# A change to a kernel

A Trainium2 kernel in raw Bass. Each change is traced through the code before it is run; then its result is given, and at the end why.

## The inputs

From the reference program:

~~~python
D_MODEL = 1024
BATCH = 1
SEQ = 256
DEPTH = 2
HEAD_DIM = 64
ATTN_SCALE = HEAD_DIM ** -0.5
ROPE_THETA = 10000.0
Q_BLOCK = 128
NEG_INF = -1e30
NORM_EPS = 1e-6
A_HEADS = D_MODEL // (4 * HEAD_DIM)
A_KV_HEADS = max(1, A_HEADS // 2)
A_WINDOW = 128
B_HEADS = D_MODEL // (4 * HEAD_DIM)
B_KV_HEADS = 1
CMP_STRIDE = 16
CMP_LEN = 2 * CMP_STRIDE
CMP_HIDDEN = 4 * HEAD_DIM
SLC_LEN = 64
SLC_TOPK = 16
NSA_WINDOW = 512
SLC_FORCED_SCORE = 1e9
C_HEAD_DIM = 128
C_HEADS = D_MODEL // (2 * C_HEAD_DIM)
CONV_WIDTH = 4
GDN_CHUNK = 64
D_FF_RAW = -(-8 * D_MODEL // 3)
D_FF = -(-D_FF_RAW // 256) * 256
A_Q = A_HEADS * HEAD_DIM
A_KV = A_KV_HEADS * HEAD_DIM
B_Q = B_HEADS * HEAD_DIM
B_KV = B_KV_HEADS * HEAD_DIM
B_GATES = 3 * B_HEADS
C_QK = C_HEADS * C_HEAD_DIM
MIX_WIDTH = A_Q + B_Q + C_QK
IN_SPLITS = (A_Q, A_KV, A_KV, B_Q, B_KV, B_KV, B_KV, B_KV, B_KV, B_KV, B_GATES, 3 * C_QK, C_QK, C_HEADS, C_HEADS)
IN_WIDTH = sum(IN_SPLITS)
N_HEADS = 16
A_HEADS_2 = 8
def setup_inputs(seed=0):
    out = dict(first_inputs(seed))
    for name, value in second_inputs(seed + 1).items():
        if name != "x":
            out[name + "_2"] = value
    return out
def setup_inputs(seed=0):
    import zlib
    import numpy as np
    out = dict(_drawn_inputs(seed))
    spreads = {}
    factors = {'attn_sinks': 5.828,
     'cmp_pe_k': 8.0,
     'cmp_pe_v': 3.861,
     'idx_k_norm_2': 3.211,
     'ffn_norm_2': 2.752,
     'conv_b_2': 2.769,
     'final_norm_2': 2.835}
    for name, (base, spread) in spreads.items():
        noise = np.random.default_rng([zlib.crc32(name.encode()), seed]).standard_normal(out[name].shape)
        drawn = base * np.exp(spread * noise) if base else spread * noise
        out[name] = jnp.asarray(drawn.astype(out[name].dtype))
    for name, factor in factors.items():
        out[name] = (out[name] * factor).astype(out[name].dtype)
    return out
~~~

## The kernel

This version passes the check below. Parts that the changes do not touch are left out, as marked.

~~~python
import concourse.bass as bass
from concourse import mybir
from contextlib import ExitStack
F32 = mybir.dt.float32
F32R = mybir.dt.float32r
ALU = mybir.AluOpType
ACT = mybir.ActivationFunctionType
AX = mybir.AxisListType
P = 128
S = 256
QT = S // P
D = 1024
KT = D // P
HD = 64
NG = 4
L1 = 2
DFF = 2816
FT = DFF // P
CH = 512
HALF = KT * CH // 2
AHEAD = 3
ADA_L = 6 * D // CH
ADA = L1 * ADA_L
ADA_FIRST = 2 * D // CH
SLOTS = 3
# ... lines 26 to 36 left out
LEVELS = 7
# ... lines 38 to 55 left out
        self.eng, self.sem, self.n = eng, sem, 0
# ... lines 57 to 64 left out
def hybrid_then_mixture(nc, xT, c, vec1, vec2, consts, dist, table, ada, w_mix, w_tok, w_cmp, w_out, w_gu, w_dn,
                        even_in, even_tail, odd_in, w_o2, w_up2, w_dn2, y, bias_dram,
                        bias_wide):
    phases = {}
# ... lines 69 to 71 left out
    ada_at = []
    KINDS = dict(columns=((2, 4), (1, 2, 3, 4)), tokens=((1, 3), (2, 3)), rows=((1, 3), (2, 3)),
                 down=((1, 2), (2,)), tail=((1, 4), (2, 3, 4)), compress=((), ()))
    def phase(name, kinds, size=HALF, ada_after=()):
        ph = phases[name] = dict(n0=count["chunk"], e0=count["event"], t0=count["tile"], u0=len(halves), chunks=len(kinds),
                                 at=[], kinds=kinds, tile_event=[])
        for j, kind in enumerate(kinds):
            ends, tiles = KINDS[kind]
            e, n = count["event"], count["chunk"]
            ph["at"].append(n)
            halves.extend((n, part, size, e + end) for part, end in enumerate(ends))
            ph["tile_event"].extend(e + t for t in tiles)
            count["event"] += ends[-1] if ends else 1
            chunk_end.append(("event", count["event"]))
            count["chunk"] += 1
            if j in ada_after:
                ada_chunks(1)
        count["tile"] = ph["t0"] + len(ph["tile_event"])
# ... lines 90 to 103 stand in the diff
    for l in range(L1):
# ... lines 105 to 114 stand in the diff
    phase("up0", UP)
    phase("down0", DOWN, FT * P // 2)
    phase("odd", ["columns"] * 4 + ["tokens"] * 2)
# ... lines 118 to 129 stand in the diff
    split_norms = [n for n in range(len(norm_input) - 1) if n != in_place]
    norm_end = [KT * (n + 1 - (n >= in_place)) for n in range(len(norm_input))]
    ctx = ExitStack()
    with ctx:
        def sb(name, shape):
            return ctx.enter_context(nc.sbuf_tensor(name, shape, F32))
        def sem(name):
            return ctx.enter_context(nc.semaphore(name))
        first_byte = (nc.sbuf_base + 31) // 32 * 32
        ring = sb("ring", [P, SLOTS, KT * CH])
        h = sb("h", [P, KT, S])
        mix = sb("mix", [P, KT, S])
        lg = sb("lg", [P, DEPTH, NG, S])
        arena = sb("arena", [P, 23104])
        sizes = dict(ring=4 * SLOTS * KT * CH, h=4 * KT * S, mix=4 * KT * S, lg=4 * DEPTH * NG * S)
        x = sb("x", [P, KT, S])
        v1 = sb("v1", [P, L1, V1W])
# ... lines 147 to 153 stand in the diff
        gain = sb("gain", [P, L1, 2, KT])
        std = sb("std", [P, S])
        rstd = sb("rstd", [P, S])
        sg = sb("sg", [P, 2, S])
        small = sb("small", [P, 176])
        pT = sb("pT", [P, 2, QT, NG * P])
        negm = sb("negm", [P, DEPTH, NG])
        sums = sb("sums", [P, DEPTH, NG])
        esink = sb("esink", [P, DEPTH, NG])
        rec = sb("rec", [P, DEPTH, NG])
        kcT = sb("kcT", [P, N_CMP])
        vc = sb("vc", [N_CMP, HD])
        hid = sb("hid", [P, 2, 2, N_CMP])
# ... lines 167 to 173 left out
        w_lo = split_part("w_lo", "ring", 0, SLOTS, KT * CH)
# ... lines 175 to 177 left out
        w_hi = split_part("w_hi", "arena", 6656, AHEAD, HALF)
        act_lo = split_part("act_lo", "arena", 0, FT, S)
        act_hi = split_part("act_hi", "arena", 12800, FT, S)
        def view(at, *shape):
            size = 1
            for n in shape:
                size *= n
            flat = arena[:, at:at + size]
            if len(shape) == 1:
                return flat
            if len(shape) == 2:
                return flat.rearrange("p (a b) -> p a b", a=shape[0])
            return flat.rearrange("p (a b c) -> p a b c", a=shape[0], b=shape[1])
# ... lines 191 to 199 left out
        act_T = view(0, FT, S)
        cv = view(FT * S, 2, 2, S)
# ... lines 202 to 222 left out
        tab_rows = view(21824, 2, BIAS_W)[0:16]
        rot = view(14336, 7, S)
# ... lines 225 to 232 stand in the diff
        wi = view(6400, QT, 16)
        max8 = view(6432, 8)
        rel = mix[:, :, :].rearrange("p (a s) n -> p a s n", a=2)
        score, work, selm = h[:, 0:2, :], h[:, 2:4, :], h[:, 4:6, :]
        bank = ctx.enter_context(nc.psum_tensor("bank", [P, 8, 512], F32))
# ... lines 238 to 243 left out
        def const(name):
            at, n = CN[name]
            return cn[:, at:at + n]
        ident = const("ident")
        upper = const("upper")
        def over(ap, n):
            return ap.rearrange("p (a m) -> p a m", a=1).to_broadcast([ap.shape[0], n, ap.shape[1]])
        def along(ap, n):
            return ap.rearrange("p (m a) -> p m a", a=1).to_broadcast([ap.shape[0], ap.shape[1], n])
# ... lines 253 to 260 left out
        c_ready = sem("c_ready")
        x_ready = sem("x_ready")
# ... lines 263 to 269 stand in the diff
        std_ready = sem("std_ready")
        hn_ready = sem("hn_ready")
# ... lines 272 to 275 left out
        mix_ready = sem("mix_ready")
# ... lines 277 to 306 left out
        mb_ready = sem("mb_ready")
# ... lines 308 to 411 left out
        def _(sp):
            sp.dma_start(c_in[:, :], c).then_inc(c_loaded, 16)
            def load(n, src, size):
                if n >= SLOTS:
                    kind, value = chunk_end[n - SLOTS]
                    sp.wait_ge(gemm_ready if kind == "event" else acc_ready, value)
                sp.dma_start(ring[:, n % SLOTS, 0:size], src).then_inc(slot_in[n % SLOTS], 16)
            def load_phase(name, src, per_chunk, size):
                ph = phases[name]
                n0, e0, chunks = ph["n0"], ph["e0"], ph["chunks"]
                turns = (chunks - SLOTS) // SLOTS if per_chunk else 0
                for j in range(min(SLOTS, chunks)):
                    load(n0 + j, src[j], size)
                if turns > 1:
                    with sp.Fori(0, turns) as i:
                        for j in range(SLOTS):
                            sp.wait_ge(gemm_ready, i * (SLOTS * per_chunk) + e0 + per_chunk * (j + 1))
                            sp.dma_start(ring[:, (n0 + j) % SLOTS, 0:size].rearrange("p (a n) -> p a n", a=1),
                                         src[bass.ds(i * SLOTS + SLOTS + j, 1)].rearrange("a p n -> p a n"))\
                                .then_inc(slot_in[(n0 + j) % SLOTS], 16)
                    done = SLOTS * (turns + 1)
                else:
                    done = min(SLOTS, chunks)
                for j in range(done, chunks):
                    load(n0 + j, src[j], size)
            full = KT * CH
            def load_ada(m):
                load(ada_at[m], ada[m], full)
            for l in range(L1):
                if l == 0:
                    for dst, src in ((dist_sb[:, :, :], dist), (table_sb[:, :], table)):
                        sp.dma_start(dst, src).then_inc(tables_in, 16)
                    load_ada(0)
                    load_ada(1)
# ... lines 446 to 448 left out
                    for m in range(2, ADA_FIRST):
                        load_ada(m)
                m = ADA_L * l + ADA_FIRST
                for j, at in enumerate(phases[f"in{l}"]["at"]):
                    load(at, w_mix[l][j], full)
# ... lines 454 to 456 left out
                            sp.dma_start(dst, src).then_inc(consts_in, 16)
                    if j in IN_ADA:
# ... lines 459 to 465 stand in the diff
                    sp.wait_ge(tab_out, 16)
                    sp.dma_start(bias_wide, bass.AP(tensor=bias_dram.tensor, offset=0,
# ... lines 468 to 474 stand in the diff
            sp.wait_ge(gemm_freed, phases["even"]["t0"])
# ... lines 476 to 479 left out
            for j in range(SLOTS, phases["even"]["chunks"]):
                load(phases["even"]["n0"] + j, even_in[j], full)
            load(phases["tail"]["n0"], even_tail, KT * TAILW)
            load_phase("o0", w_o2[0], 0, full)
            load_phase("up0", w_up2[0], 4, full)
            load_phase("down0", w_dn2[0], 2, FT * P)
            load_phase("odd", odd_in, 0, full)
            load_phase("o1", w_o2[1], 0, full)
            load_phase("up1", w_up2[1], 4, full)
            load_phase("down1", w_dn2[1], 2, FT * P)
            sp.wait_ge(h_ready, norm_end[-1])
# ... lines 491 to 493 left out
        def _(pe):
# ... lines 495 to 522 left out
            def normalised(first):
                def wait(k):
                    pe.wait_ge(h_ready, first + k + 1)
                return wait
            def mixed(done):
                def wait(k):
                    if k in (0, MIX_EARLY):
                        pe.wait_ge(mix_ready, done + (k > 0))
# ... lines 531 to 563 left out
            def tokens_chunk(name, nn, j):
                for part in range(2):
                    u = phases[name]["u0"] + 2 * nn + part
                    half_in(u)
                    w = split_half(u, CH // 2)
                    for qt in range(QT):
                        if part == 0:
                            tile_free(name, j + qt)
                        last = token_tile(bank[:, (j + qt) % 4, CH // 2 * part:CH // 2 * (part + 1)], w, 0, CH // 2,
# ... lines 573 to 575 left out
            def norm_sums(n):
                for k in range(KT):
                    if k % 2 == 0:
                        pe.wait_ge(sq_ready, 4 * n + k // 2 + 1)
                    last = nc.tensor.matmul(bank[:, 7, 0:S], const("ones"), h[:, k, :],
                                            start=(k == 0), stop=(k == KT - 1))
                last.then_inc(ssq_ready, 1)
            def ada_dots(m):
                chunk_in(ada_at[m])
                w = ring[:, ada_at[m] % SLOTS, :].rearrange("p (k n) -> p k n", k=KT)
                for k in range(KT):
                    rows = slice(32 * (k % 4), 32 * (k % 4) + 32)
                    last = nc.tensor.matmul(bank[rows, ada_bank(m), :], c_wide[:, k, :], w[:, k, :],
                                            start=k < 4, stop=k >= 4, tile_position=(0, 32 * (k % 4)))
                last.then_inc(rows_ready, 1)
            def modulations(m0, m1):
                for m in range(m0, m1):
# ... lines 593 to 604 stand in the diff
                def scores(u):
# ... lines 606 to 663 left out
            def delta_net(l, m_next):
# ... lines 665 to 672 left out
                for j, srcs in enumerate(lists):
                    group(l, 6 + j, srcs)
                pe.wait_ge(gt_copied, 13 * (l + 1))
                for ch in range(NCH):
                    last = nc.tensor.matmul(bank[:, KQ_BANKS[ch // 2], (ch % 2) * S:(ch % 2) * S + S], knT[:, ch, :],
                                            kbqT[:, ch, :, :].rearrange("p a n -> p (a n)"), start=True, stop=True)
# ... lines 679 to 689 stand in the diff
                        for i in range(4):
                            ch = 4 * half + i
                            last = nc.tensor.matmul(bank[:, half, i * P:i * P + P], MbT[:, lv % 2, ch, :],
                                                    X[:, ch, :] if lv else ident, start=True, stop=True)
                        last.then_inc(t1_ready, 1)
                    for half in range(2 if lv else 0):
                        pe.wait_ge(t1_copied, l * 2 * (LEVELS - 1) + 2 * (lv - 1) + half + 1)
                        for i in range(4):
                            ch = 4 * half + i
                            if lv < LEVELS - 1:
                                nc.tensor.matmul(bank[:, 2 + half, i * P:i * P + P], XT[:, ch, :], T1[:, ch, :],
                                                 start=True, stop=True)
                            last = nc.tensor.matmul(bank[:, 4 + half, i * P:i * P + P], T1[:, ch, :], XT[:, ch, :],
                                                    start=True, stop=True)
                        last.then_inc(dx_ready, 1)
                pe.wait_ge(x_upd, (l + 1) * 2 * LEVELS)
# ... lines 706 to 724 left out
                for i in range(GH):
                    nc.tensor.matmul(bank[:, 6, i * P:i * P + P], qdT[:, i, :], st[:, i, :], start=True, stop=False)
# ... lines 727 to 733 stand in the diff
            def projection(name, done, ready=None):
                if ready is None:
# ... lines 736 to 742 stand in the diff
                    for part in range(2):
                        pe.wait_ge(w_lo_ready, split + part)
                        w = split_half(u0 + 2 * j + part, CH // 2)
                        if j + part == 0:
                            pe.wait_ge(gemm_freed, free + 1)
                            first_tiles(w, (hi_T, h_lo), normalised(first))
                            continue
                        for m in range(2):
                            pe.wait_ge(gemm_freed, free + 2 * part + m)
                            channel_tile(bank[:, 2 * part + m, 0:S], w, m * P, (hi_T, h_lo)).then_inc(gemm_ready, 1)
                turns = 11 // SLOTS
                pe.wait_ge(gemm_freed, t0)
                with pe.Fori(0, turns) as i:
# ... lines 756 to 772 stand in the diff
                        if j == 0:
                            pe.wait_ge(hidden_ready, done - (5 if part == 0 else 0))
# ... lines 775 to 777 left out
                        for k in range(FT // 2):
                            kk = FT // 2 * part + k
# ... lines 780 to 785 stand in the diff
            last.then_inc(tab_ready, 1)
            pe.wait_ge(c_ready, 1)
            ada_dots(0)
            ada_dots(1)
            pe.wait_ge(first_in, 16 * 3)
            norm_sums(0)
            ada_dots(2)
            pe.wait_ge(std_ready, 1)
            modulations(0, ADA_FIRST - 1)
            ada_dots(ADA_FIRST - 1)
            modulations(ADA_FIRST - 1, ADA_FIRST)
            n = 0
            for l in range(L1):
                if l:
                    pe.wait_ge(mod_read, 4)
# ... lines 801 to 803 left out
                m = ADA_L * l + ADA_FIRST
                def rotate(j):
                    if 8 <= j < 14:
# ... lines 807 to 810 left out
                        nc.tensor.matmul(bank[:, 4 + t % 2, 0:S], const("rot"), raw[:, t, :], start=True, stop=True)\
# ... lines 812 to 848 left out
                ada_dots(m + 2)
# ... lines 850 to 858 left out
                modulations(m + 2, m + 3)
# ... lines 860 to 862 left out
                attention(f"hybrid{l}", m + 3)
                delta_net(l, m + 4)
# ... lines 865 to 872 stand in the diff
            n += 1
            for l, name in enumerate(("even", "odd")):
                norm_sums(n)
                j = 0
                for nn, kind in enumerate(phases[name]["kinds"]):
# ... lines 878 to 880 left out
                    else:
                        columns_chunk(name, nn, j, (hi_T, h_lo), normalised(norm_end[n] - KT))
                        j += 4
                if l == 0:
# ... lines 885 to 897 left out
                    nc.tensor.matmul(bank[:, 7, 0:S], const("halves"), tmp[:, 0, :], start=True, stop=True)\
# ... lines 899 to 918 left out
                up(f"up{l}", norm_end[n + 1] - KT)
# ... lines 920 to 923 left out
        def _(act):
            ch = Chain(act, act_chain)
            def norm_squares(n):
                ph = phases[norm_input[n]] if norm_input[n] else None
                for j in range(4):
                    if ph:
                        each = (ph["u1"] - ph["u0"]) // 4
# ... lines 931 to 936 stand in the diff
                    nc.scalar.activation(h[:, 2 * j:2 * j + 2, :], x[:, 2 * j:2 * j + 2, :], ACT.Square)\
                        .then_inc(sq_ready, 1)
                act.wait_ge(ssq_ready, n + 1)
                nc.scalar.activation(std[:, :], bank[:, 7, 0:S], ACT.Sqrt, bias=const("eps"), scale=1.0 / D)\
                    .then_inc(std_ready, 1)
                if ph:
                    high(ahead[-1])
            def norm_high(n, shift=None):
                for k in range(KT):
                    act.wait_ge(hn_ready, KT * split_norms.index(n) + k + 1)
                    if shift is None:
# ... lines 948 to 951 left out
            def high(u, turn=None, late_now=False):
                if u >= len(halves) or (u in late and not late_now):
                    return
                n, part, size, _ = halves[u]
                slot, arrived = n % SLOTS, 16 * (n // SLOTS + 1)
                if part == 0:
                    act.wait_ge(slot_in[slot], arrived if turn is None else turn * 16 + arrived)
                if u >= AHEAD:
                    used = halves[u - AHEAD][3]
                    act.wait_ge(gemm_ready, used if turn is None else turn * (4 * SLOTS) + used)
                nc.scalar.activation(w_hi[:, u % AHEAD, 0:size], ring[:, slot, part * size:(part + 1) * size], ACT.Copy)\
                    .then_inc(w_hi_ready, 1)
            def late_high(l, u0, u1):
# ... lines 965 to 971 stand in the diff
            def take(name, j, dst, src, func=ACT.Copy):
                act.wait_ge(gemm_ready, phases[name]["tile_event"][j])
                nc.scalar.activation(dst, src, func).then_inc(gemm_freed, 1)
            def attention(name, before_last=None, after_first=None):
                u0, u1 = stages[name]
                def exps(u):
# ... lines 978 to 982 left out
                    if U["sink"] is not None:
                        last = nc.scalar.activation(esink[:, b, :], esink[:, b, :], ACT.Exp)
                    last.then_inc(exps_done, 1)
                def copy_pt(u):
# ... lines 987 to 989 left out
                    for kt, m in key_tiles(u):
                        last = nc.scalar.activation(pT[0:m, u % 2, kt, :], bank[0:m, 4 + kt, :], ACT.Copy)
# ... lines 992 to 1018 left out
            def decays(l):
                act.wait_ge(g_arg, 4 * l + 3)
                nc.scalar.activation(small[:, 128:144], small[:, 128:144], ACT.Sqrt, bias=const("eps")).then_inc(g_fun, 1)
# ... lines 1022 to 1025 left out
            def delta_net(l, m_next):
# ... lines 1027 to 1030 left out
                for cc in range(2):
                    group(l, 8 + cc, knT[:, GH * cc:GH * cc + GH, :])
# ... lines 1033 to 1049 stand in the diff
                                         bank[:, half, :].rearrange("p (a n) -> p a n", a=4), ACT.Copy)
                nc.scalar.activation(wT, bank[:, 2, :].rearrange("p (a n) -> p a n", a=4), ACT.Copy).then_inc(u_copied, 1)
# ... lines 1052 to 1054 left out
                for cc in range(2):
# ... lines 1056 to 1062 left out
                    nc.scalar.activation(small[:, at], small[:, 144 + GH * cc:148 + GH * cc], ACT.Sqrt,
                                         bias=const("eps"), scale=1.0 / GD).then_inc(o_std, 1)
# ... lines 1065 to 1069 left out
            def conv_silu(l, part):
                act.wait_ge(conv_ready, 3 * l + part + 1)
                nc.scalar.activation(conv[:, 4 * part:4 * part + 4, :], conv[:, 4 * part:4 * part + 4, :], ACT.Silu)\
                    .then_inc(silu_ready, 1)
            def hidden_high(j):
# ... lines 1075 to 1082 stand in the diff
            act.wait_ge(tab_copied, 2)
            act.dma_start(bias_dram.rearrange("a h d -> h a d"), tab_rows[:, :, :]).then_inc(tab_out, 16)
            act.wait_ge(first_in, 16 * 3)
            norm_squares(0)
            for m in range(ADA_FIRST):
                ada_rows(m)
            n = 0
            for l in range(L1):
                m = ADA_L * l + ADA_FIRST
# ... lines 1092 to 1096 left out
                if l == 0:
                    high(0)
                    high(1)
                norm_high(n, mod[:, l, 0:8])
                if l == 0:
                    high(2)
                for i in range(10):
                    for j in (2 * i, 2 * i + 1):
                        take(name, j, raw[:, j, :] if j < 8 else conv_in[:, j - 8, 3:3 + S], bank[:, j % 4, 0:S])
                    high(u0 + i + AHEAD)
# ... lines 1107 to 1139 left out
                def gate_chunk(j, turn=None):
                    step = 0 if turn is None else turn * (4 * SLOTS)
                    chunk = j if turn is None else turn * SLOTS + j
                    for b in range(2):
                        act.wait_ge(gemm_ready, step + ph["e0"] + 4 * j + 2 * b + 1)
                        act.wait_ge(gemm_freed, step + ph["t0"] + 4 * j + 2 * b - 2)
                        nc.scalar.activation(sg[:, b, :], bank[:, 2 * b, 0:S], ACT.Silu).then_inc(sg_ready, 1)
# ... lines 1147 to 1149 left out
                turns = 11 // SLOTS
# ... lines 1151 to 1159 left out
            for l, name in enumerate(("even", "odd")):
# ... lines 1161 to 1165 left out
                for nn, kind in enumerate(phases[name]["kinds"]):
                    if kind == "tokens":
                        half = 0 if nn in (2, 4) else 1
# ... lines 1169 to 1210 left out
                def value_chunk(j, turn=None):
                    step = 0 if turn is None else turn * (4 * SLOTS)
                    chunk = j if turn is None else turn * SLOTS + j
                    def silu(b):
                        act.wait_ge(gemm_freed, step + ph["t0"] + 4 * j + 2 * b + 2)
                        nc.scalar.activation(sg[:, b, :], cv[:, b, 1, :], ACT.Silu).then_inc(sg_ready, 1)
# ... lines 1217 to 1239 left out
        def _(dve):
# ... lines 1241 to 1245 left out
            def normalise_tile(k, scale, out, sig):
                V.scalar_tensor_tensor(out=out[:, k, :], in0=x[:, k, :], scalar=scale[:, k:k + 1], in1=rstd[:, :],
                                       op0=ALU.mult, op1=ALU.mult).then_inc(sig, 1)
# ... lines 1249 to 1252 left out
            def normalise(n, scale, shift=None):
# ... lines 1254 to 1257 left out
                for k in range(KT):
                    dve.wait_ge(h_hi_ready, KT * split_norms.index(n) + k + 1)
# ... lines 1260 to 1269 left out
            def low(u, turn=None):
# ... lines 1271 to 1274 left out
                dve.wait_ge(w_hi_ready, u + 1 if turn is None else turn * (2 * SLOTS) + u + 1)
                V.tensor_tensor(w_lo[:, n % SLOTS, at], ring[:, n % SLOTS, at], w_hi[:, u % AHEAD, 0:size].bitcast(F32),
                                ALU.subtract).then_inc(w_lo_ready, 1)
            def mix_low(done, tiles, cs):
                dve.wait_ge(mix_hi_ready, done)
                V.tensor_tensor(mix_lo[:, tiles, cs], mix[:, tiles, cs], hi_T[:, tiles, cs].bitcast(F32), ALU.subtract)\
                    .then_inc(mix_ready, 1)
# ... lines 1282 to 1343 left out
            def softplus(l):
# ... lines 1345 to 1351 left out
                V.tensor_scalar(ga, ga, 1.0, None, ALU.add).then_inc(g_arg, 1)
# ... lines 1353 to 1357 left out
                V.tensor_copy(gB, along(g, P)).then_inc(g_ready, 1)
# ... lines 1359 to 1378 left out
            def operands(l):
# ... lines 1380 to 1397 left out
                def step6():
                    V.tensor_tensor(qd, qn[:, GH:NCH], along(eg[:, GH:NCH], GD), ALU.mult).then_inc(scaled, 1)
                    dve.wait_ge(scaled, l + 1)
                return [step0, step1, step2, step3, step4, step5, step6]
            def delta_net(l):
# ... lines 1403 to 1409 left out
                if l:
                    dve.wait_ge(mb_ready, l * LEVELS)
                V.tensor_tensor(MbT[:, 0], MT, over(const("levels")[:, 0:P], NCH), ALU.mult).then_inc(mb_ready, 1)
                for lv in range(LEVELS):
                    for half in range(2):
                        hs = slice(4 * half, 4 * half + 4)
                        if lv == 0:
                            dve.wait_ge(mb_ready, l * LEVELS + 1)
                            dve.wait_ge(t1_ready, l * 2 * LEVELS + half + 1)
# ... lines 1419 to 1421 left out
                        else:
                            dve.wait_ge(dx_ready, l * 2 * (LEVELS - 1) + 2 * (lv - 1) + half + 1)
# ... lines 1424 to 1443 left out
                for cc in range(2):
                    cs = slice(cc * P, cc * P + P)
                    dve.wait_ge(mix_hi_ready, 3 * l + cc + 2)
                    V.tensor_tensor(mix_lo[:, 4:8, cs], bank[:, (13 + cc) % 4, :].rearrange("p (a n) -> p a n", a=4),
                                    hi_T[:, 4:8, cs].bitcast(F32), ALU.subtract).then_inc(mix_ready, 1)
            def residual(name, gate):
                ph = phases[name]
                each = 2 if ph["kinds"][0] == "down" else 1
                for k in range(KT):
                    if name == "dn0" and k == KT - 1:
                        dve.wait_ge(mod_ready, ADA_L + ADA_FIRST)
                        modulation(1, 0, ADA_FIRST)
                        norm_gain(1, 0).then_inc(mod_read, 2)
                        dve.wait_ge(mod_read, 4)
# ... lines 1458 to 1494 left out
            dve.wait_ge(c_ready, 1)
            rms(0)
            n = 0
            for l in range(L1):
                if l:
                    ch(V.memset(conv_in[:, :, 0:3], 0.0))
                if l == 0:
                    dve.wait_ge(first_in, 16 * 3)
                    low(0)
                    dve.wait_ge(mod_ready, ADA_FIRST)
                    modulation(0, 0, ADA_FIRST)
                    norm_gain(0, 0).then_inc(mod_read, 1)
                    dve.wait_ge(mod_read, 1)
# ... lines 1508 to 1515 left out
                for t in range(6):
# ... lines 1517 to 1520 left out
                    V.tensor_tensor(rot[:, t, :], tmp[:, 0, :], tmp[:, 1, :], ALU.add).then_inc(rope_done, 1)
# ... lines 1522 to 1561 left out
                dve.wait_ge(mod_ready, m + 6)
                modulation(l, ADA_FIRST, ADA_L - 2)
                ch(norm_gain(l, 1))
                dve.wait_ge(w_lo_ready, phases[f"out{l}"]["u0"] + AHEAD)
# ... lines 1566 to 1568 left out
                def gate_chunk(j, turn=None):
                    step = 0 if turn is None else turn * (4 * SLOTS)
                    tiles = 0 if turn is None else turn * (2 * SLOTS)
                    for b in range(2):
                        dve.wait_ge(sg_ready, tiles + FT * l + 2 * j + b + 1)
# ... lines 1574 to 1582 left out
                turns = 11 // SLOTS
# ... lines 1584 to 1588 left out
                dve.wait_ge(mod_ready, m + 8)
# ... lines 1590 to 1596 left out
            for l, name in enumerate(("even", "odd")):
# ... lines 1598 to 1600 left out
                if l == 0:
                    dve.wait_ge(ki_std, 1)
                    ch(V.reciprocal(rstd[:, :], std[:, :]))
                    V.scalar_tensor_tensor(out=qk2[:, 24, :], in0=qk2[:, 24, :], scalar=const("knorm"), in1=rstd[:, :],
                                           op0=ALU.mult, op1=ALU.mult).then_inc(ki_ready, 1)
# ... lines 1606 to 1628 left out
                if l == 0:
                    dve.wait_ge(w_lo_ready, phases["o0"]["u0"] + AHEAD)
# ... lines 1631 to 1634 left out
                def value_chunk(j, turn=None):
                    step = 0 if turn is None else turn * (4 * SLOTS)
                    tiles = 0 if turn is None else turn * (2 * SLOTS)
                    for b in range(2):
                        dve.wait_ge(cv_ready, tiles + FT * l + 2 * j + b + 1)
                        for tap in (1, 0):
                            shift = 2 - tap
                            for half in range(2):
                                at = 4 * j + 2 * b + half
                                at = slice(at, at + 1) if turn is None else bass.ds(turn * (4 * SLOTS) + at, 1)
                                if tap == 0:
                                    dve.wait_ge(tap_done, step + 2 * FT * l + 4 * j + 2 * b + half + 1)
# ... lines 1647 to 1651 left out
                    for b in range(2):
                        dve.wait_ge(sg_ready, tiles + FT * (L1 + l) + 2 * j + b + 1)
# ... lines 1654 to 1656 left out
                        V.tensor_tensor(act_T[:, at, :], sg[:, b, :].rearrange("p (a n) -> p a n", a=1),
                                        cv[:, b, 0, :].rearrange("p (a n) -> p a n", a=1), ALU.mult).then_inc(act_ready, 1)
# ... lines 1659 to 1663 left out
                for j in range(SLOTS * turns, 11):
# ... lines 1665 to 1667 left out
            normalise_into(n, const("final2"), h, h_ready)
        @block.gpsimd
        def _(pool):
            ch = Chain(pool, pool_chain)
            G = nc.gpsimd
            def attention(name):
                u0, u1 = stages[name]
                for u in range(u0, u1):
# ... lines 1676 to 1678 left out
                    ins = G.tensor_tensor(out, out, along(rec[:, b, :], w), ALU.mult)
                    if U.get("valid") is not None:
                        ch(ins)
                        ins = G.tensor_tensor(out, out, U["valid"], ALU.mult)
                    ins.then_inc(probs_ready, 1)
            def low(u):
                n, part, size, _ = halves[u]
                at = slice(part * size, (part + 1) * size)
# ... lines 1687 to 1702 stand in the diff
                    pool.wait_ge(consts_in, 16 * 2)
                pool.wait_ge(gemm_freed, phases[f"in{l}"]["t0"] + 22)
                z4 = z.rearrange("p c (h n) -> p (c h) n", h=GH)
                G.tensor_tensor(z4, z4, over(vec(l, "gnorm"), NCH), ALU.mult).then_inc(z_scaled, 1)
                pool.wait_ge(mb_ready, l * LEVELS + 1)
                for lv in range(1, LEVELS):
                    if lv >= 2:
                        pool.wait_ge(x_upd, l * 2 * LEVELS + 2 * (lv - 1))
                    lm = const("levels")[:, lv * P:lv * P + P]
# ... lines 1712 to 1720 stand in the diff
            for name in ("even", "odd"):
                attention(name)
def shape_constants():
# ... lines 1724 to 1733 left out
    parts["ones"] = np.ones((P, P))
    parts["halves"] = i // HD == j // HD
    parts["pick"] = np.tile(i % 32 == 0, (1, 2))
    parts["upper"] = i <= j
    parts["levels"] = np.concatenate([(i // (2 * b) == j // (2 * b)) & (i // b % 2 == 0) & (j // b % 2 == 1)
                                      for b in (1 << n for n in range(LEVELS))], axis=1)
# ... lines 1740 to 1761 left out
def kernel(**inputs):
# ... lines 1763 to 1782 left out
    for l in range(L1):
        w = a["w_in"][l]
        aq, bq = w[:, 0:256].reshape(D, 4, HD), w[:, 512:768]
        first = np.concatenate([aq[:, 0], aq[:, 2], aq[:, 1], aq[:, 3], w[:, 256:384], bq, w[:, 896:960], w[:, 1024:1088],
# ... lines 1787 to 1812 left out
    arrays = dict(
        xT=a["x"][0].T.reshape(KT, P, S).transpose(1, 0, 2), c=cols(a["c"][0]),
        vec1=np.stack(vec1, axis=1), vec2=np.stack(vec2, axis=1), consts=consts, dist=dist, table=table,
        ada=np.concatenate([chunks(a["ada_w"][l], CH) for l in range(L1)]), w_mix=np.stack(w_mix), w_tok=np.stack(w_tok),
# ... lines 1817 to 1819 left out
        w_dn=np.stack([chunks(a["w_down"][l], P) for l in range(L1)]),
# ... lines 1821 to 1834 left out
~~~

## The check

Each version is built for the chip and then run in the instruction-level simulator with its race detector on. The run must end, and the outputs must be finite and agree with the reference within bounds. A version can fail by a data race, a semaphore race, a deadlock, NaN or inf, wrong values, a read of memory that it has not written, or a refusal by the build. The simulator fills memory that was never written with NaN and refuses most reads of bytes that still belong to an earlier tile. The race detector takes semaphore waits and drains, with what follows from them, as order. Queue order serves between TensorE's matmuls and transposes, except in the row-tile case below; on another engine it does not order a compute instruction's write after an earlier compute instruction's read, whatever the distance. It also counts as data races, when nothing orders them, two engines on one PSUM bank and 32-partition quadrant, reads included; two matmuls from different row tiles of one tiling mode into one bank and quadrant; and two Pool instructions in which different Q7 cores both read or both write the same 16 partitions, the cores being counted from each operand's start partition. A wait on an engine's compute instruction covers its earlier compute instructions. Most reads of SBUF or PSUM bytes last written under another tensor's name are refused, padding included.

## Change 1, to the kernel above

~~~diff
--- before.py
+++ after.py
@@ -90,14 +90,10 @@
         ph["u1"] = len(halves)
     def ada_chunks(n):
         for _ in range(n):
-            if late_ada(len(ada_at)):
-                ada_at.extend([None] * (2 + ADA_FIRST))
             ada_at.append(count["chunk"])
             chunk_end.append(("sums", len(ada_at)))
             count["chunk"] += 1
-    def late_ada(m):
-        return ADA_L - 2 <= m < ADA_L + ADA_FIRST or m >= ADA - 2
-    NEXT_ADA = (1, 3, 5, 7)
+    NEXT_ADA = (0, 2, 4, 6)
     IN_ADA = (2, 4)
     UP, DOWN, OUT = ["columns"] * 11, ["down"] * 8, ["columns"] * 2
     ada_chunks(ADA_FIRST)
@@ -105,10 +101,10 @@
         phase(f"in{l}", ["columns"] * 5 + ["tokens"], ada_after=IN_ADA)
         phase(f"tok{l}", ["rows"], KT * TOKW // 2)
         phase(f"cmp{l}", ["compress"] * 2)
-        ada_chunks(4)
+        ada_chunks(6)
         phase(f"out{l}", OUT)
         phase(f"gu{l}", UP)
-        phase(f"dn{l}", DOWN, FT * P // 2)
+        phase(f"dn{l}", DOWN, FT * P // 2, ada_after=() if l else NEXT_ADA)
     phase("even", ["columns", "columns", "tokens"] * 2 + ["columns"] * 2)
     phase("tail", ["tail"], KT * TAILW // 2)
     phase("o0", OUT)
@@ -118,12 +114,9 @@
     phase("o1", OUT)
     phase("up1", UP)
     phase("down1", DOWN, FT * P // 2)
-    ada_at.extend([None] * 2)
-    ada_alone = [m for m in range(ADA) if ada_at[m] is None]
-    on_pe = [m for m in range(ADA) if ada_at[m] is not None]
     def ada_bank(m):
         i = m % ADA_L
-        return i + 2 if i < ADA_FIRST else 2 if i == ADA_FIRST + 2 else 6
+        return i + 2 * (m < ADA_L) if i < ADA_FIRST else 2 if i == ADA_FIRST + 2 else 6
     late = [u for l in range(L1) for u in range(phases[f"out{l}"]["u0"], phases[f"out{l}"]["u0"] + AHEAD)]
     norm_input = [None, "out0", "dn0", "out1", "dn1", None, "o0", "down0", "o1", "down1"]
     in_place = 4
@@ -147,7 +140,6 @@
         v2 = sb("v2", [P, 2, V2W])
         cn = sb("cn", [P, CNW])
         c_in = sb("c_in", [P, KT])
-        c_silu = sb("c_silu", [P, KT])
         c_wide = sb("c_wide", [P, KT, 32])
         table_sb = sb("table_sb", [33, 16])
         mod = sb("mod", [P, L1, 48])
@@ -225,8 +217,6 @@
         xpe = view(16384, 2, CMP_PAIRS * N_CMP).rearrange("p a (k n) -> p a k n", k=CMP_PAIRS)
         tmp = sg
         acc = view(18432, 2, CH)
-        ada_late = view(19008, KT, CH)
-        late_sums = pT[:, :, 0, :]
         qk2 = view(0, 25, S)
         vv2 = view(12800, QT, 1024)
         bias2 = view(14912, 2, 16, S)
@@ -263,7 +253,6 @@
         acc_ready = sem("acc_ready")
         rows_ready = sem("rows_ready")
         mod_ready = sem("mod_ready")
-        late_in = sem("late_in")
         mod_read = sem("mod_read")
         sq_ready = sem("sq_ready")
         ssq_ready = sem("ssq_ready")
@@ -459,7 +448,7 @@
                         load_ada(m + IN_ADA.index(j))
                 load(phases[f"tok{l}"]["n0"], w_tok[l], KT * TOKW)
                 load_phase(f"cmp{l}", w_cmp[l], 0, full)
-                for j in range(2, 6):
+                for j in range(2, 8):
                     load_ada(m + j)
                 if l == 0:
                     sp.dma_start(v2[:, :, :], vec2).then_inc(vec2_in, 16)
@@ -468,7 +457,10 @@
                                                     ap=[[BIAS_W, 32], [0, P], [1, BIAS_W]])).then_inc(wide_out, 16)
                 load_phase(f"out{l}", w_out[l], 0, full)
                 load_phase(f"gu{l}", w_gu[l], 4, full)
-                load_phase(f"dn{l}", w_dn[l], 2, FT * P)
+                for j, at in enumerate(phases[f"dn{l}"]["at"]):
+                    load(at, w_dn[l][j], FT * P)
+                    if l == 0 and j in NEXT_ADA:
+                        load_ada(ADA_L + NEXT_ADA.index(j))
             for j in range(SLOTS):
                 load(phases["even"]["n0"] + j, even_in[j], full)
             sp.wait_ge(wide_out, 16)
@@ -593,12 +585,8 @@
                     pe.wait_ge(acc_ready, m + 1)
                     for t in range(4):
                         at = MOD_COL + 4 * m + t
-                        if ada_at[m] is not None:
-                            sums_m, ones = acc[:, m % 2, :], const("pick")[:, 0:1]
-                        else:
-                            sums_m, ones = late_sums[:, m % 2, :], const("ones")[:, 0:1]
-                        last = nc.tensor.matmul(bank[:, 7, at:at + 1], sums_m[:, t * P:t * P + P], ones,
-                                                start=True, stop=True)
+                        last = nc.tensor.matmul(bank[:, 7, at:at + 1], acc[:, m % 2, t * P:t * P + P],
+                                                const("pick")[:, 0:1], start=True, stop=True)
                     last.then_inc(mod_ready, 1)
             def attention(name, m_next=None):
                 u0, u1 = stages[name]
@@ -679,11 +667,12 @@
                     if ch % 2:
                         last.then_inc(kq_ready, 1)
                 for lv in range(LEVELS):
-                    if lv == 3:
-                        modulations(m_next, m_next + 1)
+                    if lv in (3, 4):
+                        modulations(m_next + lv - 3, m_next + lv - 2)
                     pe.wait_ge(mb_ready, l * LEVELS + lv + 1)
-                    if lv in (1, 3):
-                        ada_dots(m_next + lv // 2)
+                    if 1 <= lv <= 4:
+                        pe.wait_ge(acc_ready, m_next + lv - 1)
+                        ada_dots(m_next + lv - 1)
                     for half in range(2):
                         if lv:
                             pe.wait_ge(x_upd, l * 2 * LEVELS + 2 * (lv - 1) + half + 1)
@@ -727,7 +716,7 @@
                     last = nc.tensor.matmul(bank[:, 6, i * P:i * P + P], QKT[:, GH + i, :], U[:, GH + i, :],
                                             start=False, stop=True)
                 last.then_inc(o_ready, 1)
-                modulations(m_next + 1, m_next + 2)
+                modulations(m_next + 2, m_next + 4)
                 for cc in range(2):
                     pe.wait_ge(on_ready, 2 * l + cc + 1)
                     group(l, 13 + cc, [o_n[:, GH * cc + i, :] for i in range(GH)])
@@ -736,7 +725,7 @@
                     pe.wait_ge(mix_ready, done)
                 for nn in range(2):
                     columns_chunk(name, nn, 4 * nn, (hi_T, mix_lo), ready)
-            def up(name, first, m_next=None):
+            def up(name, first):
                 ph = phases[name]
                 u0, t0 = ph["u0"], ph["t0"]
                 def one(j, split, free):
@@ -756,17 +745,10 @@
                     for j in range(SLOTS):
                         one(j, i * (2 * SLOTS) + u0 + 2 * j + 1, i * (4 * SLOTS) + t0 + 4 * j - 3)
                 for j in range(SLOTS * turns, 11):
-                    if m_next and j == SLOTS * turns:
-                        modulations(m_next, m_next + 1)
                     one(j, u0 + 2 * j + 1, t0 + 4 * j - 3)
             def down(name, done):
                 ph = phases[name]
                 for j in range(KT):
-                    if name == "dn0" and j in NEXT_ADA:
-                        m = ADA_L + NEXT_ADA.index(j)
-                        if m == ADA_L:
-                            pe.wait_ge(mod_read, 2)
-                        modulations(m, m + 1)
                     if j >= 3:
                         pe.wait_ge(gemm_freed, ph["t0"] + j - 2)
                     for part in range(2):
@@ -780,6 +762,15 @@
                             last = three(bank[:, 4 + j % 3, 0:S], (wh[:, k, :], wl[:, k, :]),
                                          (act_hi[:, kk, :], act_lo[:, kk, :]), kk == 0, kk == FT - 1)
                         last.then_inc(gemm_ready, 1)
+                    if name == "dn0" and j in NEXT_ADA:
+                        m = ADA_L + NEXT_ADA.index(j)
+                        if m == ADA_L:
+                            pe.wait_ge(mod_read, 2)
+                        else:
+                            modulations(m - 1, m)
+                        ada_dots(m)
+                if name == "dn0":
+                    modulations(ADA_L + ADA_FIRST - 1, ADA_L + ADA_FIRST)
             pe.wait_ge(tables_in, 16 * 2)
             for a in range(2):
                 last = nc.tensor.matmul(bank[0:16, a, 0:BIAS_W], table_sb[:, :], dist_sb[:, a, :], start=True, stop=True)
@@ -865,8 +856,7 @@
                 projection(f"out{l}", 3 * (l + 1))
                 norm_sums(n + 1)
                 pe.wait_ge(std_ready, n + 2)
-                modulations(m + 6, m + 7)
-                up(f"gu{l}", norm_end[n + 1] - KT, m + 7)
+                up(f"gu{l}", norm_end[n + 1] - KT)
                 down(f"dn{l}", 11 * (l + 1))
                 n += 2
             norm_sums(n)
@@ -931,6 +921,8 @@
                         ahead = [ph["u0"] + each * j + i + AHEAD for i in range(each)]
                         for u in ahead if j < 3 else ahead[:-1]:
                             high(u)
+                        if norm_input[n] == "dn0":
+                            ada_rows(ADA_L + j)
                         act.wait_ge(gemm_freed, ph["t0"] + 2 * j + 2)
                     elif n:
                         act.wait_ge(x_ready, 2 * j + 2)
@@ -965,7 +957,7 @@
                 for u in range(u0, u1):
                     high(phases[f"out{l}"]["u0"] + u, late_now=True)
             def ada_rows(m):
-                act.wait_ge(rows_ready, on_pe.index(m) + 1)
+                act.wait_ge(rows_ready, m + 1)
                 if m >= 2:
                     act.wait_ge(mod_ready, m - 1)
                 nc.scalar.activation(acc[:, m % 2, :], bank[:, ada_bank(m), :], ACT.Copy).then_inc(acc_ready, 1)
@@ -1033,17 +1025,16 @@
                 for cc in range(2):
                     group(l, 10 + cc, kbqT[:, GH * cc:GH * cc + GH, 1, :])
                 group(l, 12, qdT)
-                act.wait_ge(mb_ready, l * LEVELS + 1)
-                late_high(l, 0, 2)
                 for lv in range(1, LEVELS):
                     for half in range(2):
                         act.wait_ge(t1_ready, l * 2 * LEVELS + 2 * lv + half + 1)
                         nc.scalar.activation(T1[:, 4 * half:4 * half + 4, :],
                                              bank[:, half, :].rearrange("p (a n) -> p a n", a=4), ACT.Copy)\
                             .then_inc(t1_copied, 1)
-                    if lv in (1, 3):
-                        ada_rows(m_next + lv // 2)
-                late_high(l, 2, AHEAD)
+                    if lv <= 4:
+                        ada_rows(m_next + lv - 1)
+                    if lv >= 3 and lv < 3 + AHEAD:
+                        late_high(l, lv - 3, lv - 2)
                 act.wait_ge(u_ready, l + 1)
                 for half in range(2):
                     nc.scalar.activation(U[:, 4 * half:4 * half + 4, :],
@@ -1075,8 +1066,7 @@
                 at = slice(2 * j, 2 * j + 2) if isinstance(j, int) else bass.ds(j * 2, 2)
                 nc.scalar.activation(act_hi[:, at, :], act_T[:, at, :], ACT.Copy).then_inc(act_hi_ready, 1)
             act.wait_ge(c_loaded, 16)
-            nc.scalar.activation(c_wide[:, :, :], along(c_in[:, :], 32), ACT.Silu)
-            nc.scalar.activation(c_silu[:, :], c_in[:, :], ACT.Silu).then_inc(c_ready, 1)
+            nc.scalar.activation(c_wide[:, :, :], along(c_in[:, :], 32), ACT.Silu).then_inc(c_ready, 1)
             act.wait_ge(tab_ready, 1)
             for a in range(2):
                 nc.scalar.activation(tab_rows[:, a, :], bank[0:16, a, 0:BIAS_W], ACT.Copy).then_inc(tab_copied, 1)
@@ -1687,16 +1677,6 @@
                 pool.wait_ge(w_hi_ready, u + 1)
                 G.tensor_tensor(w_lo[:, n % SLOTS, at], ring[:, n % SLOTS, at], w_hi[:, u % AHEAD, 0:size].bitcast(F32),
                                 ALU.subtract).then_inc(w_lo_ready, 1)
-            def weigh(m):
-                pool.dma_start(ada_late, ada[m].rearrange("p (k n) -> p k n", k=KT)).then_inc(late_in, 16)
-                pool.wait_ge(late_in, 16 * (ada_alone.index(m) + 1))
-                ch(G.tensor_tensor(ada_late, ada_late, along(c_silu, CH), ALU.mult))
-                for half in (KT // 2, KT // 4):
-                    ch(G.tensor_tensor(ada_late[:, 0:half], ada_late[:, 0:half], ada_late[:, half:2 * half], ALU.add))
-                pool.wait_ge(mod_ready, m - 1)
-                G.tensor_tensor(late_sums[:, m % 2, :], ada_late[:, 0, :], ada_late[:, 1, :], ALU.add).then_inc(acc_ready, 1)
-                pool.wait_ge(acc_ready, m + 1)
-            pool.wait_ge(c_ready, 1)
             for l in range(L1):
                 attention(f"hybrid{l}")
                 if l == 0:
@@ -1712,9 +1692,6 @@
                     G.tensor_tensor(MbT[:, lv % 2], MT, over(lm, NCH), ALU.mult).then_inc(mb_ready, 1)
                 for u in range(phases[f"out{l}"]["u0"], phases[f"out{l}"]["u0"] + AHEAD):
                     low(u)
-                pool.wait_ge(mix_ready, 3 * (l + 1))
-                for m in ada_alone[(2 + ADA_FIRST) * l:(2 + ADA_FIRST) * (l + 1)]:
-                    weigh(m)
             pool.wait_ge(w_lo_ready, phases["o0"]["u0"] + 1)
             for u in range(phases["o0"]["u0"] + 1, phases["o0"]["u0"] + AHEAD):
                 low(u)
~~~

### Trace

1. Hunks in order.
 - `ada_chunks` loses `late_ada`, so every m gets a ring chunk. `NEXT_ADA` becomes (0,2,4,6).
 - The `cmp` tail takes 6 ada chunks instead of 4, and `dn0` interleaves 4 of them.
 - `ada_alone` and `on_pe` go, and `ada_bank` gives banks 0..3 for m=12..15.
 - `c_silu`, `ada_late`, `late_sums` and `late_in` go.
 - SP loads m+2..m+7 after cmp. It calls `load_ada(12..15)` after dn chunks 0,2,4,6.
 - `modulations` always reads `acc`.
 - PE `delta_net` does dots at lv 1..4, modulations at lv 3 and 4, and two more after `o_ready`.
 - `up` loses its modulation. `down` gains `ada_dots(12..15)` and the modulations that follow them.
 - ACT `norm_squares` gains `ada_rows(ADA_L + j)` for dn0, and `ada_rows` waits `rows_ready` m+1.
 - ACT `delta_net` drops the `mb_ready` wait, does rows at lv 1..4, and spreads `late_high` over lv 3,4,5.
 - `c_wide` now increments `c_ready`. Pool `weigh` and its waits go.

2. Numbering. ADA_L=12 and ADA=24. Chunks: m=0..3 take 0..3; in0 with two ada chunks takes 4..11; tok0 is 12; cmp0 is 13,14; m=6..11 take 15..20; out0 is 21,22; gu0 is 23..33. For dn0: dn chunk 0 is 34, m=12 is 35, dn1 is 36, dn2 is 37, m=13 is 38, dn3 is 39, dn4 is 40, m=14 is 41. SP issues the same order: `load(at, w_dn[l][j], FT * P)`, then `load_ada(ADA_L + NEXT_ADA.index(j))` for j in (0,2,4,6). For l=1, in1 takes m=16,17 and the loop takes 18..23, so all 24 are covered.

3. Does `delta_net` stall at l=0, with m_next=8? PE at lv1 waits `acc_ready` 8 and does dots(8). ACT at lv1 copies T1, then does rows(8), giving acc 9. PE at lv2 waits 9 and does dots(9), and ACT rows(9) gives 10. PE at lv3 runs modulations(8), which needs acc 9, then waits 10 for dots(10). ACT rows(10) waits `mod_ready` 9, which has been given. At lv4, modulations(9) needs 10, and dots(11) waits 11, given by rows(10). Rows(11) waits `mod_ready` 10, given at the start of lv4. `modulations(10,12)` needs 11 and 12, both there. The chain runs.

4. Is bank 6 shared unsafely? Each dots waits for the previous rows through `pe.wait_ge(acc_ready, m_next + lv - 1)`. The later `bank[:, 6, ...]` output of the delta net comes after PE waited `t1_copied` for lv 5, an ACT instruction behind rows(11). That wait covers the earlier read.

5. Was the removed `mb_ready` wait needed before `late_high`? At lv 3 ACT has waited `t1_ready` for lv 3, which PE gives only after `mb_ready` l*7+4. That is stronger than l*7+1, so the order survives.

6. Can the third w_hi half be written earlier than before, at lv 5 instead of after lv 6? The first half index of out0 is 14 and that of out1 is 70, so in the passing version the early pair was w_hi slots 2,0 for l=0 and 1,2 for l=1. Every slot was already written right after the first mask, so lv 5 touches no bytes that were still needed then. Arrival: out0 chunk 22 waits chunk 19 (m=10, acc 11), given by rows(10) at lv 3, before ACT asks at lv 5. Chunk 21 waits acc 10, given at lv 2, before lv 3.

7. Are banks 0..3 free when `down` runs dots(12)? After j=0, part 1, PE has waited `hidden_ready` 11, so the gu tiles in those banks have been consumed. The first bank-7 write, modulations(12) at j=2, follows the wait on `mod_read` 2 at j=0.

8. Now the ring during dn0. SP's `load` for n waits `chunk_end[n - SLOTS]`.
 - Chunk 37 (dn2) waits chunk 34, a gemm event of dn0; fine.
 - Chunk 38 (m=13) waits `chunk_end[35]`, which is ("sums", 13), so `acc_ready` >= 13.
 - Chunk 39 (dn3) is issued behind it on the same in-order SP stream.

9. Who raises `acc_ready` to 13? With `weigh` gone, the only printed increment is in `ada_rows`. For m=12 it is called from `norm_squares(2)`, where `norm_input[2]` is "dn0", in pass j=0, and it sits after `for u in ahead if j < 3 else ahead[:-1]: high(u)`.

10. What must that loop wait for first? dn0 has 8 chunks of two halves, as `down` ends at (1, 2), so `each` = 16//4 = 4. Its first half is 14+4+22 = 40. Pass j=0 gives `ahead` = 43,44,45,46.
 - 43 is dn1 part 1; it has no slot wait.
 - 44 and 45 are dn2 (chunk 37); its load needs only dn0's event.
 - 46 is dn3 part 0, chunk 39. `high` runs `act.wait_ge(slot_in[slot], arrived)` with slot 0 and arrived 16*(13+1) = 224.

11. Can slot 0 reach 224 otherwise? It holds chunks 0,3,...,36 before, thirteen loads, so 208. Only chunk 39 gives the next 16. `late` contains only out halves, so 46 is not skipped.

12. The cycle: ACT at high(46) waits for chunk 39. SP cannot issue 39 until chunk 38 passes its wait for acc 13. Acc 13 needs `ada_rows(12)`, which is behind high(46) on ACT. PE can finish dots(12), dn1 and part of j=2, but modulations(12) also waits acc 13. In the passing version the dn loads had no ada chunk between them, so the same prefetch closed.

13. Remaining places. `c_wide` alone increments `c_ready`, and its reader waits for it. No printed use of `c_silu` or `late_in` remains. DVE's read gated on `mod_ready` m+6 may meet modulations(10,12); its position relative to `delta_net` is partly left out.

14. Weighing: the three-way cycle SP, ACT, SP in layer 0's down projection depends on no timing, since every wait in it has a single source. Nothing earlier fails on the printed lines. The forecast is a deadlock at `high(46)`, before any output is written.

Verdict before the run: it deadlocks (chance of passing: 4 in 100).

### Result

The version deadlocked.

~~~text
DeadlockException: Deadlock detected!
simulate(): machine quiescent with 64 timeline(s) still parked — deadlock:
  core 0 I-11019: parked on SemWait { wait: SyncWait { sync_type: semaphore, id: 105, ant_name: Some("slot_in0"), wait_mode: sem_ge_imm, wait_value: Some(224), wait_reg: None }, receive_overhead_ns: 4 }
  core 0 I-13485: parked on SemWait { wait: SyncWait { sync_type: semaphore, id: 121, ant_name: Some("w_hi_ready"), wait_mode: sem_ge_imm, wait_value: Some(47), wait_reg: None }, receive_overhead_ns: 7 }
  core 0 I-15854: parked on SemWait { wait: SyncWait { sync_type: semaphore, id: 141, ant_name: Some("rec_ready"), wait_mode: sem_ge_imm, wait_value: Some(9), wait_reg: None }, receive_overhead_ns: 35 }
[cut]
~~~

## Trying a fix

Step 12 found this cycle. The message shows `slot_in0` at 224, step 11's wait in `high(46)`, and `w_hi_ready` at 47, the low half behind it; the rest is cut. A repair must run `ada_rows(ADA_L + j)` before each pass's `high(ahead[3])`.

~~~diff
--- before.py
+++ after.py
@@ -921,7 +921,7 @@
                         ahead = [ph["u0"] + each * j + i + AHEAD for i in range(each)]
                         for u in ahead if j < 3 else ahead[:-1]:
+                            if norm_input[n] == "dn0" and u == ahead[2]:
+                                ada_rows(ADA_L + j)
                             high(u)
-                        if norm_input[n] == "dn0":
-                            ada_rows(ADA_L + j)
                         act.wait_ge(gemm_freed, ph["t0"] + 2 * j + 2)
                     elif n:
~~~

Rows 12 to 15 now precede high halves 45, 49, 53 and 57. Halves 46, 50 and 54 need `acc_ready` 13, 14 and 15 through chunks 38, 41 and 44, so each count is raised in time. The dots for those rows need only halves up to 41, 45, 49 and 53, already written. Remaining risks are the left-out place where `mod_read` reaches 2, the use of `acc` during `dn0`, and bank 7. These look ordered, so a pass is more likely. Chance of passing: 79 in 100.

The patched version passed the check.

The run confirms that the cycle is gone and that no race or wrong value appears; it was not run on a chip. This cures the fault and keeps the whole change. It gives up some prefetch: halves 45, 49, 53 and 57, which need no new row, also wait behind one. "must run" is too strong, since other chunk orders were not tried. "the low half behind it" rests partly on left-out lines: it is only likely `low(46)`. "the rest is cut" passes over the message's third printed wait, for `rec_ready` at 9; the line that makes it is left out.

## Why change 1 failed

The rule is that SP issues loads in order, and `load` n first waits for `chunk_end[n - SLOTS]`. A load behind a chunk that waits for a "sums" entry therefore waits for ACT too, so ACT may not wait for that load before it has given the row. Before the change the `dn` loads had no ada chunk between them.

A chip would hang too: these are ordinary semaphore waits in program order, and the Trainium skill's page "Debugging Trainium Hangs" lists unsatisfiable semaphore waits as a cause.

The trace in hindsight. Steps 8 to 12 decided it, and they hold.

Step 10's "43 is dn1 part 1; it has no slot wait" holds: the arrival of chunk 36 was awaited by the `high` for part 0, half 42.

Step 6's "The first half index of out0 is 14 and that of out1 is 70" holds too. By `KINDS`, in0 gives 5*2+2 = 12 halves, tok0 2 and cmp0 none, so 14; then out0 4, gu0 22, dn0 16 and the next 14 give 70.

Step 14's "three-way cycle SP, ACT, SP" is wrong in its count: the cycle has two engines, SP and ACT, as step 12 gives it. PE's wait in `modulations(12)` hangs on it but is no part of it.

Step 13's doubt about the `mod_ready` reader rested on left-out lines; the patched version leaves those lines as they were, and its run found no race there.

To carry over. When loads of a second kind are put into an in-order ring, check for each prefetch the slot waits of its own load and of every load queued before it: no consumer that they wait for may come behind that prefetch, on the same engine or through waits on other engines.
